# A change to a kernel

A Trainium2 kernel in raw Bass. Each change is traced through the code before it is run; then its result is given, and at the end why.

## The inputs

From the reference program:

~~~python
D_MODEL = 1024
BATCH = 1
SEQ = 2048
DEPTH = 1
DEC_BATCH = 8
DEC_SEQ = 4
PAST_LEN = 16384
PAGE_SIZE = 128
M_HEADS = 4
M_QK_DIM = 64
M_V_DIM = 128
M_WIDTH = M_HEADS * M_V_DIM
M_CHUNK = 128
FORGET_BIAS = 3.0
A_HEADS = 8
A_KV_HEADS = 2
A_GROUP = A_HEADS // A_KV_HEADS
A_HEAD_DIM = 64
A_WIDTH = A_HEADS * A_HEAD_DIM
WINDOW = 128
ROPE_THETA = 10000.0
D_FF = 2816
CONV_W = 3
EPS = 1e-6
SPLIT_SIZES = (M_HEADS * M_QK_DIM, M_HEADS * M_QK_DIM, M_WIDTH, M_WIDTH, M_HEADS, M_HEADS,
               A_WIDTH, A_KV_HEADS * A_HEAD_DIM, A_KV_HEADS * A_HEAD_DIM, 2 * D_MODEL)
D_IN_PROJ = sum(SPLIT_SIZES)
kernel_name = "hybrid_mlstm_swa_convffn_step"
F32 = jnp.float32
_drawn_inputs = setup_inputs
def setup_inputs(seed: int = 0) -> dict:
    key = jax.random.key(seed)
    ks = jax.random.split(key, 24)
    nrm = jax.random.normal
    D = D_MODEL
    return {
        "x_prompt": nrm(ks[0], (BATCH, SEQ, D), F32),
        "x_sample": nrm(ks[1], (DEC_BATCH, DEC_SEQ, D), F32),
        "state_mlstm_C": 0.5 * nrm(ks[2], (DEPTH, DEC_BATCH, M_HEADS, M_QK_DIM, M_V_DIM), F32),
        "state_mlstm_n": 0.5 * nrm(ks[3], (DEPTH, DEC_BATCH, M_HEADS, M_QK_DIM), F32),
        "state_mlstm_m": nrm(ks[4], (DEPTH, DEC_BATCH, M_HEADS), F32),
        "cache_swa_k": nrm(ks[5], (DEPTH, DEC_BATCH, WINDOW, A_KV_HEADS, A_HEAD_DIM), F32),
        "cache_swa_v": nrm(ks[6], (DEPTH, DEC_BATCH, WINDOW, A_KV_HEADS, A_HEAD_DIM), F32),
        "state_ffn_conv": nrm(ks[7], (DEPTH, DEC_BATCH, CONV_W - 1, 2 * D_FF), F32),
        "g_mix": 1.0 + 0.05 * nrm(ks[8], (DEPTH, D), F32),
        "w_in": nrm(ks[9], (DEPTH, D, D_IN_PROJ), F32) * D ** -0.5,
        "b_igate": 0.1 * nrm(ks[10], (DEPTH, M_HEADS), F32),
        "b_fgate": FORGET_BIAS + 0.5 * nrm(ks[11], (DEPTH, M_HEADS), F32),
        "g_mhead": 1.0 + 0.05 * nrm(ks[12], (DEPTH, M_HEADS, M_V_DIM), F32),
        "a_sinks": 0.5 * nrm(ks[13], (DEPTH, A_KV_HEADS, A_GROUP), F32),
        "w_a": nrm(ks[14], (DEPTH, M_WIDTH, D), F32) * M_WIDTH ** -0.5,
        "w_b": nrm(ks[15], (DEPTH, A_WIDTH, D), F32) * A_WIDTH ** -0.5,
        "w_out": nrm(ks[16], (DEPTH, D, D), F32) * D ** -0.5,
        "g_ffn": 1.0 + 0.05 * nrm(ks[17], (DEPTH, D), F32),
        "w_up": nrm(ks[18], (DEPTH, D, 2 * D_FF), F32) * D ** -0.5,
        "w_conv": nrm(ks[19], (DEPTH, CONV_W, 2 * D_FF), F32) * CONV_W ** -0.5,
        "b_conv": 0.02 * nrm(ks[20], (DEPTH, 2 * D_FF), F32),
        "w_down": nrm(ks[21], (DEPTH, D_FF, D), F32) * D_FF ** -0.5,
        "g_final": 1.0 + 0.05 * nrm(ks[22], (D,), F32),
    }
def setup_inputs(seed=0):
    import zlib
    import numpy as np
    out = dict(_drawn_inputs(seed))
    spreads = {}
    factors = {'g_mhead': 3.567, 'a_sinks': 122.508, 'b_conv': 3.761}
    for name, (base, spread) in spreads.items():
        noise = np.random.default_rng([zlib.crc32(name.encode()), seed]).standard_normal(out[name].shape)
        drawn = base * np.exp(spread * noise) if base else spread * noise
        out[name] = __import__('jax').numpy.asarray(drawn.astype(out[name].dtype))
    for name, factor in factors.items():
        out[name] = (out[name] * factor).astype(out[name].dtype)
    return out
~~~

## The kernel

This version passes the check below. Parts that the changes do not touch are left out, as marked.

~~~python
import math
from contextlib import ExitStack
import concourse.bass as bass
from concourse import mybir
F32 = mybir.dt.float32
F32R = mybir.dt.float32r
ALU = mybir.AluOpType
ACT = mybir.ActivationFunctionType
AX = mybir.AxisListType
P = 128
D = 1024
KT = D // P
# ... lines 13 to 21 left out
FF = 2816
FT = FF // P
# ... lines 24 to 67 left out
def project_phase(nc, a, scratch, ctx, ev, sb, pb, next_ev):
# ... lines 69 to 74 left out
    low, high = scratch["low"], scratch["high"]
# ... lines 76 to 79 left out
    raw = [k8(low[:, 2112 * i:2112 * i + 2112]) for i in range(WRAWS)]
# ... lines 81 to 92 left out
    xs, blank = sb("a_xs", [P, KT, SAMP]), low[:, 6400:6625]
    sout = [low[:, 6400:6528], low[:, 6528:6656], high[:, 9232:9360], sb("a_sout", [P, 66])[:]]
# ... lines 95 to 112 left out
    def _(sp):
# ... lines 114 to 146 left out
        def ahead():
# ... lines 148 to 150 left out
            sp.dma_start(low[:, 0:KT * TB].rearrange("p (k t) -> p k t", k=KT), xns[:, :, 0:TB]).then_inc(next_ev("gx_in"), 16)
            for u in range(GRAWS):
                at = KT * TB + KT * P * u
                sp.dma_start(k8(low[:, at:at + KT * P]), a["w_mix"][:, :, C_MO + P * u:C_MO + P * u + P]
# ... lines 155 to 375 left out
MO = 4
# ... lines 377 to 394 left out
def mixer_phase(nc, a, scratch, ctx, ev, sb, pb, next_ev):
# ... lines 396 to 402 left out
    low, high = scratch["low"], scratch["high"]
# ... lines 404 to 411 left out
    K = lambda name, r=P: cst[0:r, CAT[name][0]:CAT[name][1]]
# ... lines 413 to 467 left out
    raw = [low[:, KT * TB + KT * P * i:KT * TB + KT * P * i + KT * P] for i in range(GRAWS)]
    wh = [sb(f"gwh{i}", [P, KT * P], F32R) for i in range(GWS)]
    wl = [sb(f"gwl{i}", [P, KT * P], F32R) for i in range(GWS)]
    xs = low[:, 0:KT * TB]
# ... lines 472 to 1532 left out
LAST = FT - GT * GROUPS
SPANS = 5
TB = (SEQ + SAMP) // SPANS
MO = 4
SGN = MO + 2 * KT
RAWS = 3
PAIRS = 3
START = (0, 696, 1392, SEQ + SAMP)
WIDE = 348
END = PAIRS - 1
WIDTH = [(START[p + 1] - START[p]) // 2 for p in range(PAIRS)]
# ... lines 1544 to 1547 left out
TILE = list(range(GT * GROUPS, FT)) + list(range(GT * GROUPS))
# ... lines 1549 to 1572 left out
def plan():
# ... lines 1574 to 1576 left out
    for p in range(PAIRS):
        at = 0
        for part in range(len(PARTS)):
            stop = FT if part + 2 >= len(PARTS) else BEGIN[part + 1] + 1
            for r in range(at, stop):
                units += [("q", FT * p + r, j) for j in range(NQ)]
# ... lines 1583 to 1593 left out
QC = [[FIRST[AT["q", n, j]] for j in range(NQ)] for n in range(FT * PAIRS)]
# ... lines 1595 to 1597 left out
def banks():
    bank, before, count, at = [], [], [0] * 8, 0
    for v, (kind, b, i) in enumerate(PLAN):
# ... lines 1601 to 1605 left out
        elif kind == "down":
# ... lines 1607 to 1609 left out
        before.append([count[m] for m in mine])
# ... lines 1611 to 1619 left out
def pair_at(v):
    kind, n, _ = PLAN[v]
    return n if kind == "down" else n // FT
# ... lines 1623 to 1630 left out
def chunk_of_pair(e):
    v, _ = CHUNK[e]
    kind, n, i = PLAN[v]
    return FIRST[AT["down", 0, i]] if kind == "down" else QC[n % FT][i]
# ... lines 1635 to 1640 left out
def posts():
    out = {}
    for n in range(FT * PAIRS):
        v = behind(n)
        steps = (("c12", "taps1"), ("taps0",), (), (), ("product",), ("high",), ("low",))
        if PLAN[v][0] == "down":
            steps = (("c12", "taps1"), ("taps0", "product"), ("high", "low"))
# ... lines 1648 to 1665 left out
def ffn_phase(nc, a, scratch, ctx, ev, sb, pb, next_ev):
# ... lines 1667 to 1672 left out
    low, high = scratch["low"], scratch["high"]
    eps, spare = sb("f_eps", [P, 1]), sb("f_spare", [P, 1])
    gffn, gfin = sb("f_gffn", [P, KT]), sb("f_gfin", [P, KT])
    cst = sb("f_cst", [P, BLOCKS, FT, 16])
    oc = sb("f_oc", [P, BLOCKS, FT, 20])
# ... lines 1678 to 1681 left out
    with ExitStack() as early:
        es = lambda n, s, d=F32: early.enter_context(nc.sbuf_tensor(n, s, d))
        es("f_gap", [P, 2 * XT - KT * TB * 3 - 2 * TB * (KT - 1)])
        xspan = [k8(low[:, 0:KT * TB]), es("f_xspan", [P, KT, TB])]
# ... lines 1686 to 1697 left out
    xres = low[:, 0:KT * W2].rearrange("p (k t) -> p k t", k=KT)
    at = KT * W2
    ones, taps = low[:, at:at + P], low[:, at + P:at + P + 8 * FT].rearrange("p (f c) -> p f c", f=FT)
# ... lines 1701 to 1727 left out
    def shifted(p, flat, t, j):
        w = WEND if p == END else 2 * WIDTH[p]
# ... lines 1730 to 1735 left out
    def pieces(p, t, h):
        w = WIDTH[p]
# ... lines 1738 to 1741 left out
    pair_of = lambda n: n // FT
    sum_done = lambda n, w: 4 * n + SUM_ORDER.index(w) + 1
    tile_of = lambda n: TILE[n % FT]
# ... lines 1745 to 1748 left out
    def chunk_ready(engine, e):
# ... lines 1750 to 1753 left out
        elif kind == "down":
# ... lines 1755 to 1794 left out
    for _p in range(1, PAIRS):
# ... lines 1796 to 1800 left out
    for _n in range(FT):
# ... lines 1802 to 1811 left out
    for _p in range(1, PAIRS):
        _n = FT * _p
# ... lines 1814 to 1817 left out
    fin_sum = {AT["q", FT * p + 1, 6]: p - 1 for p in range(1, PAIRS)}
    fin_root = {AT["q", FT * p + 2, 0]: p - 1 for p in range(1, PAIRS)}
    fin_invert = {AT["q", FT * p + 2, 1]: p - 1 for p in range(1, PAIRS)}
# ... lines 1821 to 1823 left out
    xres_at = {AT["q", FT * p + 3 + j, 2]: (p, j) for p in range(1, PAIRS) for j in range(2)}
    xres_at.update({AT["q", 3, j]: (0, j) for j in range(2)})
    issue = {}
    for e in range(len(CHUNK)):
# ... lines 1828 to 1836 left out
        early = 8 if kind == "down" else 9 if n <= FT else 11
# ... lines 1838 to 1840 left out
        elif n >= FT:
# ... lines 1842 to 1850 left out
    def _(sp):
# ... lines 1852 to 1864 left out
        def load_role(n, name):
# ... lines 1866 to 1870 left out
            elif name in ("a11", "a12", "s3"):
                wait(sp, "h_lo", KT * SPANS)
            elif n == 1:
# ... lines 1874 to 1876 left out
            if 0 < n <= FT:
# ... lines 1878 to 1921 left out
        def stage_in(p, k):
# ... lines 1923 to 1926 left out
            elif k == 0:
                sp.wait_ge(ev("xn_out"), 128 if p == 1 else 160)
                sp.wait_ge(ev("conv0"), FT * p)
                sp.wait_ge(ev("conv1"), FT * p)
                sp.wait_ge(ev("tail_ready"), 2 * FT * p)
            elif k == 1 and p > 1:
                sp.wait_ge(ev("y_ready"), KT * (p - 1))
            wait(sp, "x_lo", 3 * (n - 1))
            w2 = 2 * WIDTH[p]
            dst = stage[n % 2].rearrange("p (h t) -> p h t", h=2)[:, :, 0:w2]
# ... lines 1937 to 1942 left out
        def xres_in(p, j):
# ... lines 1944 to 1948 left out
            w2 = 2 * WIDTH[p]
            sp.dma_start(xres[:, MO * j:MO * j + MO, 0:w2], xrs[:, MO * j:MO * j + MO, START[p]:START[p + 1]]).then_inc(ev(f"xres_in{j}"), 16)
        for o in range(1, 4):
            gates_in(0, o)
        for v, (kind, b, i) in enumerate(PLAN):
            for item in issue.get(v, ()):
                if item[0] == "unit":
                    load_unit(item[1])
                elif item[0] == "down":
                    load_down(item[1])
                elif item[0] == "parts":
# ... lines 1960 to 2003 left out
        sp.wait_ge(ev("tail_ready"), 2 * FT * PAIRS)
# ... lines 2005 to 2017 left out
    def _(pe):
        def product(out, e0, K, xhi, xlo, start=True, stop=True, low=None, at=0, last=0):
# ... lines 2020 to 2025 left out
            for lo, hi in ((0, K - last), (K - last, K)):
                for k in range(lo, hi):
                    if k % 4 == 0:
                        ready(e0 + k // 4, "w_hi", "hi_in")
                    if low:
                        wait(pe, low, at + k + 1)
# ... lines 2032 to 2043 left out
        def final_sum(p):
            w = WIDTH[p]
# ... lines 2046 to 2051 left out
        for v, (kind, b, i) in enumerate(PLAN):
            if kind in ("branch", "down"):
                if kind == "branch" and i == 0 and b > 0:
                    wait(pe, "h_lo", KT * (b + 1))
                for s in range(2):
# ... lines 2057 to 2063 left out
                    if kind == "branch":
                        product(ps[n][:, 0:TB], FIRST[v] + s, MO, lambda k: hh[:, MO * s + k, :], lambda k: hl[:, MO * s + k, :],
                                low="h_lo" if v == 0 else None, at=MO * s)
                    else:
                        part, w = i // KT, WIDTH[b]
                        g0 = FT * b + BEGIN[part]
# ... lines 2070 to 2072 left out
                        product(ps[n][:, 0:w], FIRST[v], PARTS[part], lambda k: cut(0, k), lambda k: cut(1, k),
                                start=not seeded(v))
            elif kind == "out":
# ... lines 2076 to 2079 left out
                product(ps[n][:, 0:TB], FIRST[v], KT, lambda k: mh[:, k, :], lambda k: ml[:, k, :],
                        low="mixed_lo" if i == 0 else None, at=KT * b, last=2 if i == 0 else 0,
                        start=not seeded(v))
            else:
                n, p = b, pair_of(b)
                w, (name, x, bank) = WIDTH[p], PRODUCTS[i]
                if n % FT == 0 and i == 0:
# ... lines 2087 to 2091 left out
                elif i == 1:
                    wait(pe, "q7_ready", n)
                elif i == 2:
                    wait(pe, "b_seeded", n + 1)
                elif i == 4:
                    wait(pe, "d_seeded", n + 1)
                elif i == 5:
                    wait(pe, "e_seeded", n + 1)
                elif i == 6:
                    wait(pe, "c22_ready", n + 1)
                j = XT_AT[x]
                product(ps[bank][:, 0:w], FIRST[v], 4, lambda k: xth[:, j, k, 0:w], lambda k: xtl[:, j, k, 0:w],
# ... lines 2104 to 2112 left out
    def _(act):
# ... lines 2114 to 2149 left out
        def prep_high(p, k):
            n, w = 4 * p + k, WIDTH[p]
# ... lines 2152 to 2157 left out
            elif k == 0:
                act.wait_ge(ev("mm_done"), group_done(FT * p - 1, NQ - 1))
            act.activation(xth[:, 0, k, 0:w], st[:, 0, 0:w], ACT.Copy).then_inc(ev("x_hi"), 1)
            act.activation(xth[:, 1:3, k, 0:w], st[:, 1, 0:2 * w].rearrange("p (j t) -> p j t", j=2), ACT.Copy).then_inc(ev("x_hi"), 1)
        def prep_sums_high(p, k):
            n, w = 4 * p + k, WIDTH[p]
            act.wait_ge(ev("t_ready"), n + 1)
            act.activation(xth[:, 3:7, k, 0:w], tsum[:, :, 0:w], ACT.Copy).then_inc(ev("x_hi"), 1)
        def first_seed(n):
            w = WIDTH[pair_of(n)]
# ... lines 2168 to 2172 left out
        def seventh(n):
            w = WIDTH[pair_of(n)]
# ... lines 2175 to 2177 left out
        def next_seeds(n):
            w = WIDTH[pair_of(n)]
# ... lines 2180 to 2187 left out
        def c11(n):
            w = WIDTH[pair_of(n)]
# ... lines 2190 to 2200 left out
        def kept_in(v, s):
            kind, p, i = PLAN[v]
            return xspan[p % 2][:, i, :] if kind == "out" else xres[:, i % KT, WIDTH[p] * s:WIDTH[p] * s + WIDTH[p]]
# ... lines 2204 to 2219 left out
        def scaled(n, s):
# ... lines 2221 to 2224 left out
            wait(act, "hid_ready" if s else "g_lo", n)
# ... lines 2226 to 2228 left out
        def gelu(n):
            w2 = 2 * WIDTH[pair_of(n)]
            act.wait_ge(ev("conv0"), n + 1)
            act.activation(c[0][:, 0:w2], c[0][:, 0:w2], ACT.Gelu).then_inc(ev("gelu_ready"), 1)
        def g_high(n):
            p = pair_of(n)
            w2 = 2 * WIDTH[p]
            act.wait_ge(ev("hid_ready"), n + 1)
            if n >= SLOTS_G:
                old = n - SLOTS_G
                act.wait_ge(ev("mm_done"), last_down(pair_of(old), part_of(old % FT)))
            act.activation(gh[n % SLOTS_G][0][:, 0:w2], c[0][:, 0:w2], ACT.Copy).then_inc(ev("g_hi"), 1)
        def final_square(p, x):
            k, s = x // 2, x % 2
            w = WIDTH[p]
# ... lines 2244 to 2248 left out
        def final_root(p):
            w = WIDTH[p]
# ... lines 2251 to 2253 left out
        def weighted(k):
            act.wait_ge(ev("fsq_ready"), 2 * KT * END + 2 * k + 2)
            t = xres[:, k, 0:2 * WIDTH[END]]
# ... lines 2257 to 2266 left out
        for v, (kind, b, i) in enumerate(PLAN):
            if kind == "q":
                if i == 1:
                    first_seed(b)
                elif i == 2:
                    seventh(b)
                elif i == 3:
                    next_seeds(b)
                elif i == 4:
# ... lines 2276 to 2282 left out
            for name, n in post.get(v, ()):
# ... lines 2284 to 2287 left out
                if name == "product":
# ... lines 2289 to 2336 left out
    def _(dve):
# ... lines 2338 to 2343 left out
        def weight_sum(n, w):
# ... lines 2345 to 2350 left out
            elif w == 2:
# ... lines 2352 to 2354 left out
            elif w == 3:
# ... lines 2356 to 2387 left out
        def prep_sums(p, k):
            n, w = 4 * p + k, WIDTH[p]
# ... lines 2390 to 2393 left out
            if k == 0 and p > 0:
                dve.wait_ge(ev("g_lo"), FT * p)
# ... lines 2396 to 2402 left out
        def prep_lows(p, k):
            n, w = 4 * p + k, WIDTH[p]
            st = stage[n % 2].rearrange("p (h t) -> p h t", h=2)
            dve.wait_ge(ev("x_hi"), 3 * n + 1)
            dve.tensor_tensor(xtl[:, 0, k, 0:w], st[:, 0, 0:w], xth[:, 0, k, 0:w].bitcast(F32), ALU.subtract).then_inc(ev("x_lo"), 1)
            dve.wait_ge(ev("x_hi"), 3 * n + 2)
            dve.tensor_tensor(xtl[:, 1:3, k, 0:w], st[:, 1, 0:2 * w].rearrange("p (j t) -> p j t", j=2), xth[:, 1:3, k, 0:w].bitcast(F32),
                              ALU.subtract).then_inc(ev("x_lo"), 1)
            dve.wait_ge(ev("x_hi"), 3 * n + 3)
            dve.tensor_tensor(xtl[:, 3:7, k, 0:w], tsum[:, :, 0:w], xth[:, 3:7, k, 0:w].bitcast(F32), ALU.subtract).then_inc(ev("x_lo"), 1)
        def c22(n):
            dve.wait_ge(ev("mm_done"), group_done(n, 4))
            dve.wait_ge(ev("q7_ready"), n + 1)
            wait(dve, "conv1", n)
            wait(dve, "tail_ready", 2 * n)
            for t, f in pieces(pair_of(n), u[1], 1):
                ins = dve.tensor_tensor(t, f(value), f(ps[3]), ALU.subtract)
            ins.then_inc(ev("c22_ready"), 1)
        def c21(n):
            dve.wait_ge(ev("mm_done"), group_done(n, 5))
            for t, f in pieces(pair_of(n), u[1], 0):
                ins = dve.tensor_tensor(t, f(ps[4]), f(value), ALU.add)
            ins.then_inc(ev("c21_ready"), 1)
        def taps_of(n, s):
            p, f = pair_of(n), tile_of(n)
            tap = lambda j: taps[:, f, 4 * s + j:4 * s + j + 1]
            dve.wait_ge(ev(f"scaled{s}"), n + 1)
            dve.wait_ge(ev(f"head{s}"), n + 1)
            for o, t in shifted(p, c[s], u[s], 1):
                ins = dve.scalar_tensor_tensor(o, t, tap(1), o, ALU.mult, ALU.add)
            ins.then_inc(ev(f"tap{s}"), 1)
            dve.wait_ge(ev(f"tap{s}"), n + 1)
            for o, t in shifted(p, c[s], u[s], 0):
                ins = dve.scalar_tensor_tensor(o, t, tap(0), o, ALU.mult, ALU.add)
            ins.then_inc(ev(f"conv{s}"), 1)
        def product(n):
            w2 = 2 * WIDTH[pair_of(n)]
            dve.wait_ge(ev("gelu_ready"), n + 1)
            dve.wait_ge(ev("conv1"), n + 1)
            dve.tensor_tensor(c[0][:, 0:w2], c[0][:, 0:w2], c[1][:, 0:w2], ALU.mult).then_inc(ev("hid_ready"), 1)
        def g_low(n):
            w2 = 2 * WIDTH[pair_of(n)]
            dve.wait_ge(ev("g_hi"), n + 1)
            hi, lo = gh[n % SLOTS_G]
            dve.tensor_tensor(lo[:, 0:w2], c[0][:, 0:w2], hi[:, 0:w2].bitcast(F32), ALU.subtract).then_inc(ev("g_lo"), 1)
        def final_invert(p):
            w = WIDTH[p]
            dve.wait_ge(ev("frt_ready"), 2 * p + 2)
            t = facc.rearrange("p (s t) -> p s t", s=2)[:, :, 0:w]
            dve.reciprocal(t, t).then_inc(ev("finv_ready"), 1)
            dve.wait_ge(ev("finv_ready"), p + 1)
        def y_normed(p, k):
            w = WIDTH[p]
            two = lambda t: t.rearrange("p (s t) -> p s t", s=2)
            t = two(xres[:, k, 0:2 * w])
            dve.scalar_tensor_tensor(t, t, gfin[:, k:k + 1], two(facc)[:, :, 0:w], ALU.mult, ALU.mult).then_inc(ev("y_ready"), 1)
        h_low(0, 0)
        w_low(0)
        w_low(1)
        for k in range(1, KT):
            h_low(0, k)
        dve.memset(ones, 1.0)
        dve.memset(eps[:], EPS)
        dve.memset(oc[:], 0.0).then_inc(ev("fones_ready"), 1)
        for e in range(2, FIRST[2]):
            w_low(e)
        split = FIRST[2]
        residuals = 0
        for v, (kind, b, i) in enumerate(PLAN):
            if kind == "q":
                if i == 5:
                    c22(b)
                elif i == 6:
                    c21(b)
            names = post.get(v, ())
            for n, w in sums_at.get(v, ()):
                weight_sum(n, w)
            for e in range(split, split_until(v)):
                w_low(e)
            split = max(split, split_until(v))
            for name, n in names:
                if name == "taps1":
# ... lines 2485 to 2491 stand in the diff
            if kind == "branch":
                wait(dve, "sg_ready", KT * b + i + 1)
                dve.wait_ge(ev("mm_done"), DONE[v] - 1)
                dve.tensor_tensor(gate_tile(i, 0), gate_tile(i, 0), ps[BANK[v][0]][:, 0:TB], ALU.mult).then_inc(ev(f"ps_read{BANK[v][0]}"), 1)
                if i:
                    mixed_low(b, i - 1)
                dve.wait_ge(ev("mm_done"), DONE[v])
                dve.tensor_tensor(gate_tile(i, 1), gate_tile(i, 1), ps[BANK[v][1]][:, 0:TB], ALU.mult).then_inc(ev(f"ps_read{BANK[v][1]}"), 1)
                if b > 0 and 2 <= i < 6:
                    if i == 2:
                        invert(b - 1)
                    for k in (2 * i - 4, 2 * i - 3):
                        x_normed(b - 1, k)
            elif kind == "out":
                if i == 0:
                    mixed_low(b, KT - 1)
                    residuals += len(span_halves(b))
                    dve.wait_ge(ev("xr_in"), 16 * residuals)
                if not seeded(v):
                    dve.wait_ge(ev("mm_done"), DONE[v])
                    t = xspan[b % 2][:, i, :]
                    dve.tensor_tensor(t, ps[BANK[v][0]][:, 0:TB], t, ALU.add).then_inc(ev(f"ps_read{BANK[v][0]}"), 1)
                if b + 1 < SPANS and 3 <= i < 7:
                    for k in (2 * i - 6, 2 * i - 5):
                        if k < MO:
                            h_gate(b + 1, k)
                        h_low(b + 1, (k + MO) % KT)
            elif kind == "down":
                part, o = i // KT, i % KT
                w = WIDTH[b]
                if part == 0 and o % MO == 0:
                    dve.wait_ge(ev(f"xres_in{o // MO}"), 16 * (b + 1))
                for s in range(0 if seeded(v) else 2):
                    dve.wait_ge(ev("mm_done"), DONE[v] - 1 + s)
                    t = xres[:, o, w * s:w * s + w]
                    dve.tensor_tensor(t, ps[BANK[v][s]][:, 0:w], t, ALU.add).then_inc(ev(f"ps_read{BANK[v][s]}"), 1)
            if v in span4_at:
                if v == min(span4_at):
                    invert(SPANS - 1)
                for k in span4_at[v]:
                    x_normed(SPANS - 1, k)
            if v in prep_low:
                prep_lows(*prep_low[v])
            if v in prep_at:
                prep_sums(*prep_at[v])
            if v in fin_invert:
                final_invert(fin_invert[v])
            if v in fin_y:
                y_normed(*fin_y[v])
        final_invert(END)
        w = WIDTH[END]
        two = lambda t: t.rearrange("p (s t) -> p s t", s=2)
        for k in range(KT):
            dve.wait_ge(ev("y_weighted"), k + 1)
            t = two(xres[:, k, 0:2 * w])
            dve.tensor_tensor(t, t, two(facc)[:, :, 0:w], ALU.mult).then_inc(ev("y_ready"), 1)
    @block.gpsimd
    def _(pool):
        def copy(dst, src):
            unit = ones[:, 0:1] if len(src.shape) == 2 else (ones[:, 0:1, None] if len(src.shape) == 3 else ones[:, 0:1, None, None])
            return pool.tensor_tensor(dst, src, unit.to_broadcast(list(src.shape)), ALU.mult)
        def mix(b, o):
            for i in range(2):
                evacuated(pool, AT["branch", b, o], i)
            pool.tensor_tensor(gate_tile(o, 0), gate_tile(o, 0), gate_tile(o, 1), ALU.add).then_inc(ev("mixed"), 1)
        def total(b, o):
            wait(pool, "sq_ready", KT * b + o + 1)
            if o:
                wait(pool, "acc_ready", KT * b + o)
                pool.tensor_tensor(acc, acc, sq[o % 2], ALU.add).then_inc(ev("acc_ready"), 1)
            else:
                wait(pool, "st_done", b)
                copy(acc, sq[0]).then_inc(ev("acc_ready"), 1)
        def head(n, s):
            p, f = pair_of(n), tile_of(n)
            wait(pool, f"conv{s}", n)
            if n % FT == 0:
                wait(pool, "x_lo", 12 * (p + 1))
            ins = copy(u[s][:, 0:2], oc[:, 1, f, 2 * s:2 * s + 2])
            if p == END:
                ins = copy(by_half(u[s], 0), cst[:, :, f, 8 * s:8 * s + 8].rearrange("p h (s j) -> p h s j", s=BS))
            ins.then_inc(ev(f"head{s}"), 1)
        def tail(n, s):
            p, f = pair_of(n), tile_of(n)
            pool.wait_ge(ev("c22_ready" if s else "c12_ready"), n + 1)
            pool.wait_ge(ev(f"head{s}"), n + 1)
            w = WEND if p == END else 2 * WIDTH[p]
            ins = copy(oc[:, 1, f, 2 * s:2 * s + 2], u[s][:, w:w + 2])
# ... lines 2580 to 2585 stand in the diff
            wait(pool, "fsq_ready", 2 * KT * p + x + 1)
            t = facc[:, WIDE * s:WIDE * s + w]
            if k:
                wait(pool, "facc_ready", 2 * KT * p + x - 1)
                pool.tensor_tensor(t, t, fsq[x % 2][:, 0:w], ALU.add).then_inc(ev("facc_ready"), 1)
            else:
                wait(pool, "y_ready", KT * p)
                copy(t, fsq[x % 2][:, 0:w]).then_inc(ev("facc_ready"), 1)
        pool.wait_ge(ev("fones_ready"), 1)
        for v, (kind, b, i) in enumerate(PLAN):
            if kind == "branch":
                mix(b, i)
            elif kind == "out":
                total(b, i)
            if v == AT["q", 0, 0]:
                for s in (1, 0):
                    head(0, s)
            for name, n in post.get(v, ()):
# ... lines 2604 to 2612 stand in the diff
                for x in (2 * (i % KT), 2 * (i % KT) + 1):
                    final_total(END, x)
def build(nc, a):
    scratch = {
        "normed": nc.dram_tensor("xn_rows", [P, KT, (CHUNKS + 1) * P], F32).ap(),
        "rows": nc.dram_tensor("proj_rows", [CHUNKS + 1, P, WROW], F32).ap(),
        "mixed": nc.dram_tensor("mixer_rows", [P, KT, SEQ + SAMP], F32).ap(),
        "maxima": nc.dram_tensor("chunk_maxima", [CHUNKS, MH * P], F32).ap(),
        "gates": nc.dram_tensor("gate_rows", [SPANS, SGN, P, TB], F32).ap(),
        "x_res": nc.dram_tensor("x_rows", [P, KT, SEQ + SAMP], F32).ap(),
        "x_norm": nc.dram_tensor("xn_ffn_rows", [P, KT, SEQ + SAMP], F32).ap(),
        "up_parts": nc.dram_tensor("up_parts", [FT, 4, 2, P, QUAD], F32).ap(),
        "down_parts": nc.dram_tensor("down_parts", [len(PARTS) * KT, 2, P, QUAD], F32).ap(),
    }
    def events_of(tag):
        events = {}
        def ev(name):
            if name not in events:
                events[name] = nc.alloc_semaphore(tag + name)
            return events[name]
        return ev, events
    (ev_a, all_a), (ev_m, all_m), (ev_f, _) = (events_of(t) for t in ("a_", "m_", "f_"))
    def phase(program, ev, next_ev):
        with ExitStack() as ctx:
            program(nc, a, scratch, ctx, ev, lambda n, s, d=F32: ctx.enter_context(nc.sbuf_tensor(n, s, d)),
                    lambda n, s: ctx.enter_context(nc.psum_tensor(n, s, F32)), next_ev)
    with ExitStack() as outer:
        for name, width in (("low", 2 * KT * TB), ("high", HIGH), ("ghd", MO)):
            scratch[name] = outer.enter_context(nc.sbuf_tensor("both_" + name, [P, width], F32))
        phase(project_phase, ev_a, ev_m)
        nc.clear_and_free_semaphores(list(all_a.values()))
        nc.all_engine_barrier()
        phase(mixer_phase, ev_m, ev_f)
        nc.clear_and_free_semaphores(list(all_m.values()))
        nc.all_engine_barrier()
        phase(ffn_phase, ev_f, None)
def kernel(**inputs):
    import numpy as np
    import concourse.bacc as _bacc
    from concourse.bass_utils import run_bass_kernel_spmd as _run
    g = {k: np.asarray(v) for k, v in inputs.items()}
    f = np.float32
    x = np.zeros((CHUNKS + 3, P, KT, P), f)
    x[:CHUNKS] = g["x_prompt"][0].reshape(CHUNKS, P, KT, P).transpose(0, 3, 2, 1)
    xs = g["x_sample"].reshape(SAMP, D)
    x[CHUNKS, :, :, :SAMP] = xs.reshape(SAMP, KT, P).transpose(2, 1, 0)
    xb = np.concatenate([g["x_prompt"][0].reshape(BLOCKS, PT, D), xs.reshape(BLOCKS, BS * STEPS, D)], 1)
    xb = xb.transpose(0, 2, 1).reshape(BLOCKS, KT, P, T)
    w = g["w_in"][0].reshape(KT, P, -1).transpose(1, 0, 2)
    wmix = np.concatenate([w[..., 0:1536], w[..., 1544:2312], w[..., 1536:1544]], -1)
    def tiled(w, k):
        w = w.reshape(k, P, -1, P).transpose(2, 1, 0, 3)
        return w.reshape(w.shape[0], P, k * P)
    gate = tiled(g["w_in"][0][:, 2312:], KT).reshape(2, KT, P, KT * P).transpose(1, 0, 2, 3)
    br = np.stack([tiled(g["w_a"][0], 4), tiled(g["w_b"][0], 4)], 1)
    up = tiled(g["w_up"][0], KT).reshape(2, FT, P, KT * P).transpose(1, 0, 2, 3)
    dn = g["w_down"][0]
    w_dn = np.stack([tiled(dn[i * GT * P:(i + 1) * GT * P], GT) for i in range(GROUPS)])
    w_dl = tiled(dn[GROUPS * GT * P:], LAST)
    taps = np.concatenate([g["w_conv"][0], g["b_conv"]], 0).reshape(4, 2, FT, P).transpose(2, 3, 1, 0).reshape(FT, P, 8)
    state = g["state_ffn_conv"][0].reshape(BLOCKS, BS, 2, 2, FT, P).transpose(0, 4, 5, 3, 1, 2).reshape(BLOCKS, FT, P, 16)
    pos = np.zeros((CHUNKS + 2, P), np.int32)
    pos[:CHUNKS] = np.arange(SEQ).reshape(CHUNKS, P)
    pos[CHUNKS, :SAMP] = 16384 + np.arange(SAMP) % STEPS
    inv = np.power(f(10000.0), -(np.arange(0, HD, 2).astype(f) / f(HD)), dtype=f)
    ang = (pos.astype(f)[..., None] * inv).astype(f).astype(np.float64)
    cos, sin = np.cos(ang).astype(f), np.sin(ang).astype(f)
    rope = np.stack([np.concatenate([cos, cos], -1), np.concatenate([-sin, sin], -1)], 2)
    ins = {
        "x": x, "xb": xb, "consts": _C, "rope": rope, "w_mix": wmix, "w_gate": gate, "w_br": br,
        "w_out": tiled(g["w_out"][0], KT), "w_up": up, "w_dn": w_dn, "w_dl": w_dl, "taps": taps, "conv_state": state,
        "g_mix": g["g_mix"][0].reshape(KT, P).T, "g_ffn": g["g_ffn"][0].reshape(KT, P).T,
        "g_final": g["g_final"].reshape(KT, P).T,
        "b_igate": g["b_igate"][0], "b_fgate": g["b_fgate"][0], "a_sinks": g["a_sinks"].reshape(-1),
        "g_mhead": g["g_mhead"].reshape(-1),
        "cache_k": g["cache_swa_k"][0].reshape(SEQS, WIN, P).transpose(1, 0, 2),
        "cache_v": g["cache_swa_v"][0].reshape(SEQS, WIN, P).transpose(1, 0, 2),
        "state_cn": np.concatenate([g["state_mlstm_C"][0], g["state_mlstm_n"][0][..., None]], -1).transpose(1, 2, 0, 3),
        "state_m": np.repeat(g["state_mlstm_m"][0], STEPS, 0),
    }
    outs = {"o_pk": (P, P), "o_pv": (P, P), "o_pcn": (MH, DK, DA), "o_pm": (1, MH),
            "o_sk": (SEQS, WIN, P), "o_sv": (SEQS, WIN, P), "o_scn": (MH, DK, SEQS, DA),
            "o_sm": (SEQS, MH), "o_conv": (BLOCKS + 1, FT, P, 20), "o_y": (BLOCKS, KT, P, T)}
# ... lines 2696 to 2716 left out
~~~

## The check

Each version is built for the chip and then run in the instruction-level simulator with its race detector on. The run must end, and the outputs must be finite and agree with the reference within bounds. A version can fail by a data race, a semaphore race, a deadlock, NaN or inf, wrong values, a read of memory that it has not written, or a refusal by the build. The simulator fills memory that was never written with NaN and refuses most reads of bytes that still belong to an earlier tile.

## Change 1, to the kernel above

~~~diff
--- before.py
+++ after.py
@@ -2485,7 +2485,7 @@
                     taps_of(n, 1)
                 elif name == "taps0":
                     taps_of(n, 0)
-                elif name == "product":
+                elif name == "product" and n >= FT:
                     product(n)
                 elif name == "low":
                     g_low(n)
@@ -2580,6 +2580,11 @@
             if p == END:
                 ins = copy(oc[:, :, f, 4 + 8 * s:12 + 8 * s].rearrange("p h (s j) -> p h s j", s=BS), by_half(u[s], STEPS))
             ins.then_inc(ev("tail_ready"), 1)
+        def first_product(n):
+            w2 = 2 * WIDTH[0]
+            pool.wait_ge(ev("gelu_ready"), n + 1)
+            pool.wait_ge(ev("conv1"), n + 1)
+            pool.tensor_tensor(c[0][:, 0:w2], c[0][:, 0:w2], c[1][:, 0:w2], ALU.mult).then_inc(ev("hid_ready"), 1)
         def final_total(p, x):
             k, s = x // 2, x % 2
             w = WIDTH[p]
@@ -2604,9 +2609,11 @@
                 if name == "c12":
                     for s in (1, 0):
                         tail(n, s)
-                    if n + 1 < FT * PAIRS:
-                        for s in (0, 1):
-                            head(n + 1, s)
+                if name == "product" and n < FT:
+                    first_product(n)
+                if name == "low" and n + 1 < FT * PAIRS:
+                    for s in (0, 1):
+                        head(n + 1, s)
             for p, x in fin_sq.get(v, ()):
                 final_total(p, x)
             if kind == "down" and b == END and i // KT + 1 == len(PARTS):
~~~

### Trace

1. Hunks in order.
 - DVE post loop: `elif name == "product" and n >= FT` limits DVE's `product` to n = 22..65. It touches c[0], c[1] and `hid_ready`.
 - GpSimd: new `first_product(n)`, same waits, operands and increment, with width `2 * WIDTH[0]`.
 - GpSimd post loop: `first_product` runs at "product" for n = 0..21. `head(n + 1, s)` moves from "c12" to "low" for every n, in order s = 0, 1. It touches u[s], `head0`, `head1`, and waits on `conv0`, `conv1`, `x_lo`.

2. Coverage and width. FT = 2816/128 = 22. START gives pair 0 a width of (696 - 0)/2 = 348. `pair_of(n) = n // FT` is 0 for n = 0..21, so `2 * WIDTH[0]` = 696 equals the old w2. n = 21 goes to GpSimd and n = 22 to DVE, so each n has exactly one product. When DVE's test is false at n < 22, the later printed branch asks for name "low", so no other action is taken by mistake.

3. Operand legality. `pool.tensor_tensor(c[0], c[0], c[1], ALU.mult)` is an elementwise multiply; the in-place form is already used for `acc`. c[0] and c[1] are SBUF operands. Both inputs lie in each core's own partitions, so the Trainium skill's warning about consecutive Pool instructions reading another core's partitions does not bite. No PSUM operand appears. The operands are named in the enclosing phase function and were already used by the other engines. The fp32 multiply has unchanged meaning.

4. Does GpSimd read finished data? c[0] at n = 0: DVE's taps0 ends with `conv0` = 1, ACT's `gelu` waits for it and increments `gelu_ready` to 1, and GpSimd waits for 1. c[1]: taps1 ends with `conv1` = 1, also waited for. The first, middle (n = 11, both waits at 12) and last (n = 21, both at 22) trips have the same form. Closed by the two `pool.wait_ge` lines.

5. Can anyone overwrite c while GpSimd works? `scaled(n, 1)` waits `hid_ready` >= n, so c[1] for tile 1 is rewritten only after the product of tile 0 completes. `scaled(n, 0)` waits `g_lo` >= n. The chain behind it is product, `hid_ready`, `g_high`, `g_hi`, `g_low`, `g_lo`. DVE's next taps wait for `scaled{s}`, so they inherit both.
 `product` no longer comes ahead of DVE's later writes in DVE's own order; the waits must cover them, as before. At the pair boundary, `prep_sums(1, 0)` waits `g_lo` >= 22, which comes after `hid_ready` = 22 through the same chain. `stage_in` waits only for `conv0`, `conv1` and `tail_ready`, which covers the readers of u but not a product's read of c. The allocation of `stage` is left out. In the earlier version those waits likewise did not cover DVE's read of c[1] after `conv1`, which the race detector would have seen if they overlapped.

6. DVE's `g_low(n)` reads c[0], now written by GpSimd. It waits `g_hi` >= n + 1; ACT increments that after `act.wait_ge(ev("hid_ready"), n + 1)`. The write is ordered through ACT.

7. Two engines increment `hid_ready`: can they be confused? GpSimd takes it 0 to 22, DVE 22 to 66. DVE's 23rd needs `gelu_ready` >= 23. ACT's gelu(22) needs `conv0` = 23, hence `scaled0` = 23, hence `g_lo` >= 22, hence g_high(21), which waited for `hid_ready` >= 22. So GpSimd's last increment is complete and consumed before DVE's first can be issued. No wait for 22 or less can be met by DVE.

8. Later heads: is anything starved? The printed consumers of head(n + 1) are `taps_of(n + 1, s)` and `tail(n + 1, s)`. Both belong to the posts of n + 1: "taps1" and "c12" first. In both printed step lists "low" is the last step of n. Part of `posts` is left out, but DVE's `taps0` for n + 1 already needed `g_low(n)` through `scaled0`, and the lists are filled in n order. At n = 0 the separate `head(0, s)` at AT["q", 0, 0] remains. At n = 65 the guard `n + 1 < FT * PAIRS` still stops it. For n = 21 and n = 43 the head of the next pair is still issued by "low".
 `c22` and `c21`, which fill u[1] from PSUM, wait on `tail_ready`, not on a head; `tail` is not moved. The body of `c11` is left out.

9. A cycle through the new GpSimd waits? Take n = 5. GpSimd reaches `first_product(5)` after tail(5). It needs gelu(5), which needs taps0(5), which needs head0 = 6. That head was issued at "low" of n = 4, before tail(5) on GpSimd. DVE's taps0 is listed before "product", or in the same post before it. ACT then needs `hid_ready` = 6 only at "high", listed after. PE's wait for `c22_ready` leads to DVE's c22(6), which needs `tail_ready` >= 12 and `conv1` >= 6; both come from the "c12" and "taps1" steps, issued before the product. No edge returns to GpSimd.

10. Pair boundary, n = 21. head(22) waits `x_lo` >= 12 * 2 = 24. Those counts come from `prep_lows(1, k)` after `prep_sums(1, 0)`, which waits `g_lo` >= 22, which now needs GpSimd's `first_product(21)`. Had the head stayed at "c12", GpSimd would wait for x_lo in front of the product that x_lo needs: a cycle. With the move, GpSimd does tail(21), first_product(21), then head(22). `stage_in(1, 0)` needs `tail_ready` >= 44, also given by tail(21). The cycle does not form. For n = 43 the product is DVE's, and head(44) waits `x_lo` >= 36 after its tail; `stage_in(2, 1)` needs `y_ready` >= 8 from pair 0, finished by work of pair 1.

11. Does the later head race with other accesses to u? head(n + 1) writes u[s][:, 0:2] and, for END, `by_half(u[s], 0)`. Readers of the old values are taps of n, covered by `wait(pool, f"conv{s}", n)`; tail(n) reads other columns, `u[s][:, w:w + 2]` and, for END, `by_half(u[s], STEPS)`. `c22` and `c21` fill the bodies through `pieces`, whose ranges are left out; they had no wait on a head in either version. New-pair writes into u remain behind the `x_lo` wait. `oc` columns read by head(22) were written by tail(0), for the same tile; DVE's `c22(21)` waits `tail_ready` >= 42 before the taps of 21, which give the `conv{s}` count that head(22) waits for.

12. Weighing. The riskiest access is GpSimd's in-place write of c[0] with its read of c[1]. It is closed before by `gelu_ready` and `conv1`, and after by `hid_ready` in `scaled` and `g_high`. The likeliest hang, x_lo against g_lo at n = 21, is closed by moving the head behind the product. The shared `hid_ready` is ordered at 22. What remains is the hidden bodies of `c11`, `posts` and the aliases; no printed line gives a fault there. The forecast is a pass.

Verdict before the run: it passes the check (chance of passing: 87 in 100).

### Result

The version passed the check. It also gave the right result on a Trainium2 chip.

## Why change 1 passed

A near version deadlocked:

~~~text
DeadlockException: Deadlock detected!
simulate(): machine quiescent with 8 timeline(s) still parked — deadlock:
  Core 0: ACT waits for PL, PL waits for DVE, DVE waits for ACT.
  Core 0: ACT is stuck at I-31461 (EventSemaphore, just before kernel.py:2240): f_hid_ready (Sem203) is 21 and must be >= 22. PL I-38614 (TensorTensor, kernel.py:2587) would add 1, but comes 4 instructions after I-38608, where PL is stuck; 44 more instructions would add to it.
[cut]
~~~

From that version to this one:

~~~diff
--- before.py
+++ after.py
@@ -2610,9 +2610,9 @@
                     for s in (1, 0):
                         tail(n, s)
-                    if n + 1 < FT * PAIRS:
-                        for s in (0, 1):
-                            head(n + 1, s)
                 if name == "product" and n < FT:
                     first_product(n)
+                if name == "low" and n + 1 < FT * PAIRS:
+                    for s in (0, 1):
+                        head(n + 1, s)
             for p, x in fin_sq.get(v, ()):
                 final_total(p, x)
~~~

The place most likely to break is n = 21. `first_product(21)` now sits on GpSimd's in-order queue, and `head(22, s)` must wait `x_lo` >= 12 * 2 = 24. Those counts come through `prep_lows(1, k)`, behind `prep_sums(1, 0)`, whose `dve.wait_ge(ev("g_lo"), FT * p)` asks for 22. The 22nd `g_lo` needs ACT's `g_high(21)`, which needs `hid_ready` >= 22, and that increment is the product of tile 21.

The line that keeps it right is `if name == "low" and n + 1 < FT * PAIRS:`. It puts the head behind the product.

The near version left the heads under "c12". Its message shows `f_hid_ready` at 21 with ACT needing 22, and the missing add in PL I-38614, 4 instructions after I-38608, where PL is stuck. The message names the ring ACT, PL, DVE but not the waits of PL and DVE. PL's is likely `x_lo` in `head(22, s)`; DVE's is a wait for ACT, so it is likely on `g_hi` in `g_low(21)`; `g_lo` is counted by DVE itself, and `prep_sums` comes behind that step. The 44 further adders are DVE's products for n = 22 to 65.

The passing kernel before the change had the head at "c12" safely, because DVE made the product without GpSimd. The rule comes from the code; the message confirms the ring.

The trace in hindsight. The forecast was right. Step 10 decided it: it found the cycle with the head at "c12" and the move that breaks it, which is the near version's deadlock.

These statements are false. Step 9 says ACT needs `hid_ready` = 6 "only at "high"". `scaled(6, 1)` also waits `hid_ready` >= 6, as step 5's own reading of `scaled(n, 1)` shows. The conclusion stands, since that wait belongs to the next tile. Step 5 says `stage_in` waits "only" for `conv0`, `conv1` and `tail_ready`; the printed code also waits for `xn_out` and `x_lo` (and for `y_ready` at k = 1, p > 1), though at `stage_in(1, 0)` none of them covers the product's read of c. Step 8 says `c22` and `c21` wait on `tail_ready`; only `c22` does, and `c21` waits for `mm_done` and follows `c22` in DVE's order.

Steps 5, 8 and 11 left the allocation of `stage`, part of `posts` and the ranges of `pieces` open. The simulator run with its race detector settles those for the check, and the chip gave the right result in the run reported.

To carry over. When work moves onto another engine's in-order queue, check every wait already ahead of it there for a chain back to the moved work, above all at the boundary trip where an extra wait such as `x_lo` at `n % FT == 0` appears.
